# Ordering of ScalarE and VectorE reads of the transposed, normalised activations in PSUM, in the norm stage ahead of the feed-forward products

A Trainium2 kernel in raw Bass, reviewed for correctness before it was run.

## The reference

~~~python
import jax, jax.numpy as jnp
from jax import lax
import numpy as np
D_MODEL = 1024
BATCH = 1
SEQ = 1024
DEPTH = 1
SB_HEADS = 16
SB_HEAD_DIM = 64
SB_WIDTH = SB_HEADS * SB_HEAD_DIM
SB_BLOCK = 128
GLA_HEADS = 4
GLA_KEY_WIDTH = D_MODEL // 2
GLA_VALUE_WIDTH = D_MODEL
GLA_DK = GLA_KEY_WIDTH // GLA_HEADS
GLA_DV = GLA_VALUE_WIDTH // GLA_HEADS
GLA_GATE_RANK = 16
GLA_GATE_TAU = 16.0
GLA_CHUNK = 64
D_FF = -(-8 * D_MODEL // (3 * 256)) * 256
RMS_EPS = 1e-6
IN_SIZES = (SB_WIDTH, SB_WIDTH, SB_WIDTH,
            GLA_KEY_WIDTH, GLA_KEY_WIDTH, GLA_VALUE_WIDTH, GLA_VALUE_WIDTH, GLA_GATE_RANK,
            D_MODEL, D_MODEL)
IN_WIDTH = sum(IN_SIZES)
kernel_name = "hybrid_stickbreak_gla_gated_block"
def rms_norm(x, g):
    xf = x.astype(jnp.float32)
    y = xf * lax.rsqrt(jnp.mean(xf * xf, axis=-1, keepdims=True) + RMS_EPS)
    return (y * g.astype(jnp.float32)).astype(x.dtype)
def stick_breaking_attention(q, k, v):
    b, h, s, dh = q.shape
    nb = s // SB_BLOCK
    scale = dh ** -0.5
    kf = k.astype(jnp.float32)
    vf = v.astype(jnp.float32)
    key_pos = jnp.arange(s)
    def block(i):
        start = i * SB_BLOCK
        qb = lax.dynamic_slice_in_dim(q, start, SB_BLOCK, axis=2).astype(jnp.float32)
        z = jnp.einsum('bhtd,bhsd->bhts', qb, kf) * scale
        q_pos = start + jnp.arange(SB_BLOCK)
        mask = key_pos[None, :] < q_pos[:, None]
        log_not = jnp.where(mask, jax.nn.log_sigmoid(-z), 0.0)
        after = lax.cumsum(log_not, axis=3, reverse=True) - log_not
        w = jnp.where(mask, jnp.exp(jax.nn.log_sigmoid(z) + after), 0.0)
        return jnp.einsum('bhts,bhsd->bhtd', w, vf)
    o = lax.map(block, jnp.arange(nb))
    o = jnp.transpose(o, (1, 0, 3, 2, 4)).reshape(b, s, h * dh)
    return o.astype(v.dtype)
def gla_chunked(q, k, v, log_a):
    b, h, s, dk = q.shape
    dv = v.shape[-1]
    nc = s // GLA_CHUNK
    def to_chunks(t):
        t = t.astype(jnp.float32)
        return jnp.moveaxis(t.reshape(b, h, nc, GLA_CHUNK, t.shape[-1]), 2, 0)
    qc = to_chunks(q * (dk ** -0.5))
    kc = to_chunks(k)
    vc = to_chunks(v)
    gc = to_chunks(log_a)
    causal = jnp.tril(jnp.ones((GLA_CHUNK, GLA_CHUNK), dtype=bool))
    def step(state, inp):
        qi, ki, vi, gi = inp
        cum = jnp.cumsum(gi, axis=2)
        o_inter = jnp.einsum('bhck,bhkv->bhcv', qi * jnp.exp(cum), state)
        diff = cum[:, :, :, None, :] - cum[:, :, None, :, :]
        decay = jnp.where(causal[:, :, None], jnp.exp(jnp.minimum(diff, 0.0)), 0.0)
        scores = jnp.einsum('bhik,bhjk,bhijk->bhij', qi, ki, decay)
        o_intra = jnp.einsum('bhij,bhjv->bhiv', scores, vi)
        last = cum[:, :, -1:, :]
        state = (state * jnp.exp(last[:, :, 0, :])[..., None]
                 + jnp.einsum('bhck,bhcv->bhkv', ki * jnp.exp(last - cum), vi))
        return state, o_inter + o_intra
    state0 = jnp.zeros((b, h, dk, dv), jnp.float32)
    _, o = lax.scan(step, state0, (qc, kc, vc, gc))
    o = jnp.moveaxis(o, 0, 2).reshape(b, h, s, dv)
    return jnp.transpose(o, (0, 2, 1, 3)).astype(v.dtype)
def setup_inputs(seed: int = 0) -> dict:
    key = jax.random.key(seed)
    ks = jax.random.split(key, 16)
    f32 = jnp.float32
    nrm = lambda k, shape, fan_in: jax.random.normal(k, shape, f32) * (fan_in ** -0.5)
    gain = lambda k, shape: 1.0 + 0.02 * jax.random.normal(k, shape, f32)
    return {
        "x": jax.random.normal(ks[0], (BATCH, SEQ, D_MODEL), f32),
        "norm1_g": gain(ks[1], (DEPTH, D_MODEL)),
        "w_in": nrm(ks[2], (DEPTH, D_MODEL, IN_WIDTH), D_MODEL),
        "sb_q_norm_g": gain(ks[3], (DEPTH, SB_HEAD_DIM)),
        "sb_k_norm_g": gain(ks[4], (DEPTH, SB_HEAD_DIM)),
        "gla_gate_w2": nrm(ks[5], (DEPTH, GLA_GATE_RANK, GLA_KEY_WIDTH), GLA_GATE_RANK),
        "gla_gate_b": 0.1 * jax.random.normal(ks[6], (DEPTH, GLA_KEY_WIDTH), f32),
        "gla_out_norm_g": gain(ks[7], (DEPTH, GLA_DV)),
        "w_branch_sb": nrm(ks[8], (DEPTH, SB_WIDTH, D_MODEL), SB_WIDTH),
        "w_branch_gla": nrm(ks[9], (DEPTH, GLA_VALUE_WIDTH, D_MODEL), GLA_VALUE_WIDTH),
        "w_out": nrm(ks[10], (DEPTH, D_MODEL, D_MODEL), D_MODEL),
        "norm2_g": gain(ks[11], (DEPTH, D_MODEL)),
        "w_ffn_gate": nrm(ks[12], (DEPTH, D_MODEL, D_FF), D_MODEL),
        "w_ffn_up": nrm(ks[13], (DEPTH, D_MODEL, D_FF), D_MODEL),
        "w_ffn_down": nrm(ks[14], (DEPTH, D_FF, D_MODEL), D_FF),
    }
def reference(x, norm1_g, w_in, sb_q_norm_g, sb_k_norm_g, gla_gate_w2, gla_gate_b,
              gla_out_norm_g, w_branch_sb, w_branch_gla, w_out, norm2_g,
              w_ffn_gate, w_ffn_up, w_ffn_down):
    b, s, _ = x.shape
    split_points = [int(v) for v in np.cumsum(IN_SIZES)[:-1]]
    for l in range(DEPTH):
        h = rms_norm(x, norm1_g[l])
        proj = h @ w_in[l]
        (sb_q, sb_k, sb_v, gla_q, gla_k, gla_v, gla_r, gla_lr,
         gate_sb, gate_gla) = jnp.split(proj, split_points, axis=-1)
        heads_sb = lambda t: jnp.transpose(t.reshape(b, s, SB_HEADS, SB_HEAD_DIM), (0, 2, 1, 3))
        q_a = heads_sb(rms_norm(sb_q.reshape(b, s, SB_HEADS, SB_HEAD_DIM), sb_q_norm_g[l]).reshape(b, s, SB_WIDTH))
        k_a = heads_sb(rms_norm(sb_k.reshape(b, s, SB_HEADS, SB_HEAD_DIM), sb_k_norm_g[l]).reshape(b, s, SB_WIDTH))
        o_sb = stick_breaking_attention(q_a, k_a, heads_sb(sb_v))
        gate_logit = (gla_lr @ gla_gate_w2[l] + gla_gate_b[l]).astype(jnp.float32)
        log_a = jax.nn.log_sigmoid(gate_logit) / GLA_GATE_TAU
        heads_k = lambda t: jnp.transpose(t.reshape(b, s, GLA_HEADS, GLA_DK), (0, 2, 1, 3))
        v_b = jnp.transpose(gla_v.reshape(b, s, GLA_HEADS, GLA_DV), (0, 2, 1, 3))
        o_b = gla_chunked(heads_k(gla_q), heads_k(gla_k), v_b, heads_k(log_a))
        o_gla = rms_norm(o_b, gla_out_norm_g[l]).reshape(b, s, GLA_VALUE_WIDTH) * jax.nn.silu(gla_r)
        merged = (jax.nn.sigmoid(gate_sb) * (o_sb @ w_branch_sb[l])
                  + jax.nn.sigmoid(gate_gla) * (o_gla @ w_branch_gla[l]))
        x = x + merged @ w_out[l]
        h2 = rms_norm(x, norm2_g[l])
        x = x + (jax.nn.silu(h2 @ w_ffn_gate[l]) * (h2 @ w_ffn_up[l])) @ w_ffn_down[l]
    return x
_drawn_inputs = setup_inputs
def setup_inputs(seed=0):
    import zlib
    import numpy as np
    out = dict(_drawn_inputs(seed))
    spreads = {}
    factors = {'norm1_g': 3.243,
     'sb_q_norm_g': 22.578,
     'sb_k_norm_g': 29.11,
     'gla_gate_b': 3.792,
     'gla_out_norm_g': 8.0,
     'norm2_g': 11.349}
    for name, (base, spread) in spreads.items():
        noise = np.random.default_rng([zlib.crc32(name.encode()), seed]).standard_normal(out[name].shape)
        drawn = base * np.exp(spread * noise) if base else spread * noise
        out[name] = __import__('jax').numpy.asarray(drawn.astype(out[name].dtype))
    for name, factor in factors.items():
        out[name] = (out[name] * factor).astype(out[name].dtype)
    return out
~~~

## The kernel before

This version failed with a data race:

~~~text
PsumBankConflict: PSUM bank conflict (core 0): DVE READ(ff_tr0) and the earlier Activation READ(ff_tr0) both use PSUM bank 0, partitions 0-31, and nothing orders them: the earlier instruction is Activation instruction #892 and engine DVE is only synchronized with Activation instructions through #891. Two engines may not access one 2048-byte PSUM bank within the same 32-partition quadrant at the same time, reads included and whether or not their bytes overlap (here partitions 0-127 on Activation and 0-127 on DVE): the bank is one single-ported RAM per partition and the hardware does not arbitrate. On trn2 the NEFF runs to completion and NRT reports TRAINIUM_NC_ERROR_TYPE_PSUM_COLLISION (NRT_EXEC_COMPLETED_WITH_ERR, code 1004), a colliding read can return corrupted data and a colliding Activation or DVE write is mostly dropped; measured for every pairing of a PE write, an Activation read or write and a DVE read or write in one block, clean across quadrants and across banks. Order the two with a semaphore wait, or put them on different banks. (neuron-cc's scheduler fences such pairs, in a pass concourse does not run; Tile serializes the accesses to each PSUM bank.)
Prior Instruction I-7721 : ACT TensorCopy wait:S[ff_tr_done]>=1 out=[dt.float32r@ff_h0_hi_set:[[2048, 128], [512, 4], [1, 128]]] in=[dt.float32@ff_tr0_set:[[512, 128], [1, 512]]]  update:S[ff_b_high]++1
[cut]
~~~

Parts that the change does not touch are left out, as marked.

~~~python
from contextlib import ExitStack
import numpy as np
import concourse.bass as bass
from concourse import mybir
F32 = mybir.dt.float32
F32R = mybir.dt.float32r
I32 = mybir.dt.int32
BF16 = mybir.dt.bfloat16
ALU = mybir.AluOpType
ACT = mybir.ActivationFunctionType
AX_X = mybir.AxisListType.X
ds = bass.ds
P = 128
S = 1024
D = 1024
KT = D // P
TT = S // P
HALF = 512
NH = S // HALF
EPS = 1e-6
SB_HEADS, SB_DH = 16, 64
PAIRS = SB_HEADS * SB_DH // P
GLA_HEADS, GLA_DK, GLA_DV = 4, 128, 256
LR = 16
TAU = 16.0
FF = 2816
SBQ, SBK, SBV = 0, 1024, 2048
GLQ, GLK, GLV, GLR, GLLR = 3072, 3584, 4096, 5120, 6144
GATE = 6160
# ... lines 30 to 46 left out
class Weights:
    def __init__(self, nc, ctx, name, ring):
        self.nc, self.ring, self.base = nc, ring, 0
        sb = lambda n, dt: ctx.enter_context(nc.sbuf_tensor(f"{name}_{n}", [P, ring, D], dt))
        sem = lambda n: ctx.enter_context(nc.semaphore(f"{name}_{n}"))
        self.ones = ctx.enter_context(nc.sbuf_tensor(f"{name}_ones", [P, 64], F32))
# ... lines 53 to 96 left out
def constants(nc, ctx):
    sb = lambda n, shape, dt: ctx.enter_context(nc.sbuf_tensor(n, shape, dt))
# ... lines 99 to 102 left out
    made = ctx.enter_context(nc.semaphore("const_made"))
# ... lines 104 to 129 left out
def norm_transposed(nc, c, name, src, x, g_all, ssq, gain, hT, W, following):
# ... lines 131 to 133 left out
    with ExitStack() as ctx:
        sb = lambda n, shape, dt=F32: ctx.enter_context(nc.sbuf_tensor(f"{name}_{n}", shape, dt))
        sem = lambda n: ctx.enter_context(nc.semaphore(f"{name}_{n}"))
# ... lines 137 to 139 left out
        bank = [ctx.enter_context(nc.psum_tensor(f"{name}_t{i}", [P, 4, P], F32)) for i in range(4)]
# ... lines 141 to 150 left out
        with nc.Block() as block:
            @block.sync
            def _(sp):
                for i in range(TT if src is not None else 1):
                    if src is not None:
                        sp.dma_start(x[:, i, :], src[i * P:(i + 1) * P, :]).then_inc(x_loaded[i], 16)
                    if i == 0:
                        sp.dma_start(g_all[:], gain[0].partition_broadcast(P)).then_inc(g_loaded, 16)
                for n, w in enumerate(following):
                    W.load(sp, 0, n, w)
            @block.scalar
# ... lines 162 to 226 left out
SLOTS = 32
SCORE_SLOT = [0, 1, 2, 3, 4, 5, 6, 7, 9, 11, 12, 13, 14, 15, 16, 17]
SCORE_STEPS = [(hh, tb) for hh in range(2) for tb in range(TT)]
WEIGHT_STEPS = [(hh, g, j) for hh in range(2) for g in range(NH) for j in range(4 * g + 4)]
WEIGHT_SLOT = 7
NSC, NWT = len(SCORE_STEPS), len(WEIGHT_STEPS)
STACKS = 12
SB_CHAIN = 22
LAST_GATES = 3
SB_TILES = 3 + 4 * (PAIRS - 1) + LAST_GATES
LAST_LATER = 2
MS_SLOT = [6, 10, 13, 17]
V_SLOT = [25, 27]
SPREAD_SLOT = [14, 18]
def stick_breaking(nc, c, hT, w_in, qk_gains, osb_t, gates_t, W, following, ot, ot_out):
    with ExitStack() as ctx:
        sb = lambda n, shape, dt: ctx.enter_context(nc.sbuf_tensor(f"sb_{n}", shape, dt))
        ps = lambda n, shape: ctx.enter_context(nc.psum_tensor(f"sb_{n}", shape, F32))
        sem = lambda n: ctx.enter_context(nc.semaphore(f"sb_{n}"))
# ... lines 246 to 266 left out
        G = [ps(f"g{h}", [P, HALF]) for h in range(NH)]
        Z = [ps(f"z{b}", [P, S]) for b in range(2)]
        T = ps("t", [P, HALF])
        O = ps("o", [P, HALF])
# ... lines 271 to 304 left out
        with nc.Block() as block:
# ... lines 306 to 379 left out
            def _(pe):
                pe.sem_inc(av_done, 2)
                pe.sem_inc(t_done, NWT)
                def fill(it_units, step, eighth, use):
# ... lines 384 to 388 left out
                    ins = project_part(nc, G[half][:], W.tile(step), hT, half, part, 4)
# ... lines 390 to 700 left out
GLA_SLOTS = 48
CHUNKS = S // P
LEVELS = 8
GLA_UNITS = 6
GLA_TILES = GLA_UNITS * (GLA_HEADS + 1)
GLA_TASKS = 9
GLA_T = CHUNKS + 8
GLA_CHAIN = 13
N_MADE = 3 + 3 * (LEVELS - 1) + 1
def linear_attention(nc, c, hT, w_in, w2, gate_b, out_gain, ogla_t, gates_t, W, following):
    with ExitStack() as ctx:
        sb = lambda n, shape, dt=F32: ctx.enter_context(nc.sbuf_tensor(f"gla_{n}", shape, dt))
        ps = lambda n, shape: ctx.enter_context(nc.psum_tensor(f"gla_{n}", shape, F32))
        sem = lambda n: ctx.enter_context(nc.semaphore(f"gla_{n}"))
# ... lines 715 to 723 left out
        X = sb("x", [P, LEVELS - 1, S])
        q_in, k_out = sb("q_in", [P, S]), sb("k_out", [P, S])
        C = sb("c", [P, S])
        E = sb("e", [P, 2, S])
        dec = sb("dec", [P, CHUNKS])
        vt = sb("vt", [P, 2, S])
        V = sb("v", [P, CHUNKS, GLA_DV])
        RT = sb("rt", [P, 2, S])
# ... lines 732 to 738 left out
        G = [ps(f"g{h}", [P, HALF]) for h in range(NH)]
        SC = ps("s", [P, LEVELS, P])
        O = [ps(f"o{b}", [P, HALF]) for b in range(2)]
        ST = ps("st", [P, HALF])
        T = ps("t", [P, HALF])
# ... lines 744 to 767 left out
        N_LAST_GATES = 6
        def blocks(t, half):
            return t.rearrange("p (b a h) -> p b a h", a=2, h=half)
        with nc.Block() as block:
            @block.sync
            def _(sp):
# ... lines 774 to 780 left out
                cols = [(GLQ, GLA_DK), (GLK, GLA_DK), (GLV, GLA_DV), (GLV + P, GLA_DV), (GLR, GLA_DV), (GLR + P, GLA_DV)]
                for n, (col, _) in enumerate(cols):
                    if n >= 2:
                        W.load(sp, 0, n, weight_cols(w_in, col))
                def body(it, last):
                    for n, (col, width) in enumerate(cols):
                        src = GATE + (10 + n) * P if last else it * width + (col + width)
                        W.load(sp, GLA_UNITS * it, GLA_UNITS + n, weight_cols(w_in, src))
# ... lines 789 to 827 left out
            def _(pe):
                def fill(lot, step, eighth, use):
# ... lines 830 to 834 left out
                    ins = project_part(nc, G[half][:], W.tile(step), hT, half, part, 4)
# ... lines 836 to 852 left out
                def low_rank():
                    pe.wait_ge(lr_split, 2)
                    for half in range(NH):
                        pe.wait_ge(g_free[half], 2)
                        steps = [(a, b, k) for a, b in ((lr_hi, hT[0]), (lr_hi, hT[1]), (lr_lo, hT[0])) for k in range(KT)]
                        for n, (a, b, k) in enumerate(steps):
                            ins = nc.tensor.matmul(G[half][0:LR, :], a[:, k, :], b[:, k, half * HALF:(half + 1) * HALF],
                                                   start=(n == 0), stop=(n == len(steps) - 1))
# ... lines 861 to 1172 left out
def merge_and_project(nc, o_t, osb_out, gates_t, weights, w_out, x, y, W, merged, ssq):
    OUTS = TT * NH
    ROUND = 2 * NH + OUTS
    with ExitStack() as ctx:
        sb = lambda n, shape, dt=F32: ctx.enter_context(nc.sbuf_tensor(f"mp_{n}", shape, dt))
        sem = lambda n: ctx.enter_context(nc.semaphore(f"mp_{n}"))
# ... lines 1179 to 1181 left out
        ps = lambda n: ctx.enter_context(nc.psum_tensor(f"mp_{n}", [P, HALF], F32))
# ... lines 1183 to 1203 left out
        with nc.Block() as block:
            @block.sync
            def _(sp):
# ... lines 1207 to 1211 left out
                def prologue():
                    for n, (b, k) in enumerate(row_tiles):
                        if n == TT - 1:
                            sp.wait_ge(osb_out, 16 * (PAIRS + 1))
# ... lines 1216 to 1241 left out
            def _(pool):
                def step(i, u, last):
                    j = 2 * i + u
                    for n, done in enumerate((base(j) - 2, base(j), base(j) + NH)[:1 if last else 3]):
                        W.split(pool, 6 * i, 2 + 3 * u + n, (pe_done, done))
                steps(pool, lambda: None, step)
            @block.scalar
            def _(act):
# ... lines 1250 to 1254 left out
                def prologue():
                    for n, (b, k) in enumerate(row_tiles):
                        act.wait_ge(o_loaded[n % TT], 16 * (n // TT + 1))
                        nc.scalar.copy(parts[b][0][:, k, :], y[:, n % TT, :]).then_inc(hi_done, 1)
# ... lines 1259 to 1271 left out
            def _(dve):
# ... lines 1273 to 1298 left out
                def prologue():
                    for n, (b, k) in enumerate(row_tiles):
                        dve.wait_ge(hi_done, n + 1)
                        nc.vector.tensor_tensor(parts[b][1][:, k, :], y[:, n % TT, :], parts[b][0][:, k, :],
# ... lines 1303 to 1319 left out
            def _(pe):
                def unit(b, lot, n, j):
                    W.take(pe, lot, n)
                    for half in range(NH):
                        pe.wait_ge(acc_free, 4 * j + NH * b + half + 1)
                        project_part(nc, acc[b][half][:], W.tile(n), parts[b], half, 0, 1).then_inc(pe_done, 1)
                def first_unit(b):
                    W.take(pe, 0, b)
                    pe.wait_ge(acc_free, NH * b + NH)
                    w = W.tile(b)
                    for k in range(KT):
                        pe.wait_ge(lo_done, KT * b + k + 1)
                        for half in range(NH):
                            for n, (wp, xp) in enumerate(((0, 0), (0, 1), (1, 0))):
                                ins = nc.tensor.matmul(acc[b][half][:], w[wp][:, k, :],
                                                       parts[b][xp][:, k, half * HALF:(half + 1) * HALF],
# ... lines 1336 to 1341 left out
                def step(i, u, last):
# ... lines 1343 to 1349 left out
                    for o in range(OUTS):
                        rows, cols = slice(o // NH * P, (o // NH + 1) * P), slice((o % NH) * HALF, (o % NH + 1) * HALF)
                        pe.wait_ge(out_free, OUTS * j + o + 1)
                        for q, (m, w) in enumerate(((m_hi, hi), (m_hi, lo), (m_lo, hi))):
                            ins = nc.tensor.matmul(outs[o % 4][:], m[:, rows], w[:, cols], start=(q == 0), stop=(q == 2))
                        ins.then_inc(pe_done, 1)
# ... lines 1356 to 1358 left out
def norm_and_feed_forward(nc, c, ssq, y, gain, w_gate, w_up, w_down, out):
    PAIR = 2 * P
    N = FF // PAIR
    KH = KT // 2
    Q = KH * P
    RING = 6
    NP = 14
    ND = TT * NH
    PP = TT // 2
    SLOTS_PER = NP + 4
    P1, P2, P3, P5, P6, P7, P4 = range(7)
    G, U = 0, 1
    with ExitStack() as ctx:
        sb = lambda n, shape, dt=F32, stack=ctx: stack.enter_context(nc.sbuf_tensor(f"ff_{n}", shape, dt))
        sem = lambda n: ctx.enter_context(nc.semaphore(f"ff_{n}"))
# ... lines 1374 to 1377 left out
        raw_d = sb("raw_d", [P, 2, D])
        s_tmp = [sb(f"s_tmp_{n}", [P, KH, P]) for n in "gu"]
        sb("below_h", [P, TT, D])
        h = [[sb(f"h{op}_{n}", [P, KH, HALF], F32R) for n in ("hi", "lo")] for op in range(7)]
        w_hi = [sb(f"w_hi{i}", [P, KH, P], F32R) for i in range(RING)]
        w_lo = [sb(f"w_lo{i}", [P, KH, P], F32R) for i in range(RING)]
        with ExitStack() as norm:
            xg = sb("xg", [P, 4, D], stack=norm)
            g_all = sb("g_all", [P, D], stack=norm)
            b12 = sb("b12", [P, 2, KH, P], stack=norm)
        y_hi = sb("y_hi", [P, 2, NH, HALF], F32R)
        y_lo = sb("y_lo", [P, 2, NH, HALF], F32R)
        cg = [sb(f"cg{i}", [P, HALF]) for i in range(2)]
        u = [sb(f"u{i}", [P, HALF]) for i in range(2)]
        with ExitStack() as norm:
            tr = [norm.enter_context(nc.psum_tensor(f"ff_tr{i}", [P, KH, P], F32)) for i in range(8)]
        ps = lambda n: ctx.enter_context(nc.psum_tensor(f"ff_{n}", [P, HALF], F32))
        X, Y, A, E = [[ps(f"{n}_{m}") for m in "gu"] for n in ("x", "y", "a", "e")]
        down = [E[0], E[1], A[0], A[1]]
        g_loaded = sem("g_loaded")
        dve_step = sem("dve_step")
        xg_ready = sem("xg_ready")
        tr_done = sem("tr_done")
        b12_kept = sem("b12_kept")
        b_high, b_low = sem("b_high"), sem("b_low")
        t_made, t_high, t_low = sem("t_made"), sem("t_high"), sem("t_low")
        raw_loaded = [sem(f"raw_loaded_{n}") for n in "gud"]
        s_made = sem("s_made")
        w_high, w_ready = sem("w_high"), sem("w_ready")
        gu_done, d_done = sem("gu_done"), sem("d_done")
        kept = sem("kept")
        c_step = sem("c_step")
        sig_ready, y_ready = sem("sig_ready"), sem("y_ready")
        y_high, y_low = sem("y_high"), sem("y_low")
        d_free = sem("d_free")
        out_done = sem("out_done")
        D_TILES = [4, 5, 6, 7, 0, 1, 2, 3]
        D_GROUPS = [(nh, t) for nh in range(NH) for t in D_TILES]
        ROW = {P1: (0, 0), P2: (0, 1), P3: (0, 1), P5: (1, 0), P6: (0, 0), P4: (1, 1)}
        def operand(m, p):
            if p == P7:
                return s_tmp[m][:]
            f, k = ROW[p]
            return raw[m][:, k * KH:(k + 1) * KH, f * P:(f + 1) * P]
        def down_operand(n):
            nh, f = n // 2, n % 2
            return raw_d[:, f, nh * HALF:(nh + 1) * HALF].rearrange("p (k c) -> p k c", k=KH)
        QUADS = [(0, 0), (0, 1), (1, 1), (1, 0)]
        C_GATE, C_UP = (0, 1, 0, 1), (0, 0, 1, 0)
        STEPS = 12
        first = lambda chunk: SLOTS_PER * chunk
        d_first = lambda chunk: SLOTS_PER * chunk + NP
        ring = lambda n: (NP + n) % RING
        with nc.Block() as block:
            @block.sync
            def _(sp):
                def load_pair(m, w, col):
                    sp.dma_start(raw[m][:], w.rearrange("(k p) c -> p k c", p=P)[:, :, ds(col, PAIR)]
                                 ).then_inc(raw_loaded[m], 16)
                def load_down(row):
                    sp.dma_start(raw_d[:], w_down[ds(row, PAIR), :].rearrange("(f p) c -> p f c", p=P)
                                 ).then_inc(raw_loaded[2], 16)
                sp.dma_start(g_all[:], gain[0].partition_broadcast(P)).then_inc(g_loaded, 16)
                load_pair(G, w_gate, 0)
                load_pair(U, w_up, 0)
                sp.wait_ge(t_low, 4 * PP)
                load_down(0)
                with sp.Fori(0, N - 1, 1) as ch:
                    sp.wait_ge(w_ready, first(ch) + NP - 1)
                    load_pair(G, w_gate, ch * PAIR + PAIR)
                    sp.wait_ge(w_ready, first(ch) + NP)
                    load_pair(U, w_up, ch * PAIR + PAIR)
                    sp.wait_ge(w_ready, d_first(ch) + 4)
                    load_down(ch * PAIR + PAIR)
                for n, (nh, t) in enumerate(D_GROUPS):
                    cols = slice(nh * HALF, (nh + 1) * HALF)
                    sp.wait_ge(d_free, 4 + ND * (N - 1) + n + 1)
                    sp.dma_start(out[t * P:(t + 1) * P, cols], y[:, t, cols]).then_inc(out_done, 16)
                sp.wait_ge(out_done, 16 * ND)
            @block.gpsimd
            def _(pool):
                def low(slot, m, p, count):
                    pool.wait_ge(w_high, count)
                    nc.gpsimd.tensor_tensor(w_lo[slot][:], operand(m, p), w_hi[slot][:], ALU.subtract
                                            ).then_inc(w_ready, 1)
                def sums_1(m, ch):
                    (a11, a21, a22) = (raw[m][:, 0:KH, 0:P], raw[m][:, 0:KH, P:PAIR], raw[m][:, KH:KT, P:PAIR])
                    pool.wait_ge(raw_loaded[m], 16 * ch + 16)
                    nc.gpsimd.tensor_tensor(s_tmp[m][:], a11, a21, ALU.subtract).then_inc(s_made, 1)
                    nc.gpsimd.tensor_tensor(a21, a21, a22, ALU.add).then_inc(s_made, 1)
                def sum_2(m, ch):
                    pool.wait_ge(s_made, 8 * ch + 2 * m + 1)
                    nc.gpsimd.tensor_tensor(raw[m][:, 0:KH, 0:P], raw[m][:, KH:KT, P:PAIR], s_tmp[m][:], ALU.subtract
                                            ).then_inc(s_made, 1)
                def sum_4(m, ch):
                    a12 = raw[m][:, KH:KT, 0:P]
                    pool.wait_ge(s_made, 8 * ch + 5 + m)
                    nc.gpsimd.tensor_tensor(a12, a12, raw[m][:, 0:KH, 0:P], ALU.subtract).then_inc(s_made, 1)
                def gate_up(ch, slot, at, norm=lambda pair: None):
                    norm(0)
                    norm(1)
                    for m in (G, U):
                        sums_1(m, ch)
                    norm(2)
                    for n, p in enumerate((P1, P2, P3, P5, P6, P7, P4)):
                        for m in (G, U):
                            low(slot(2 * n + m), m, p, at + 2 * n + m + 1)
                        if p == P2:
                            norm(3)
                            for m in (G, U):
                                sum_2(m, ch)
                            for m in (G, U):
                                sum_4(m, ch)
                def down_low(ch):
                    for n in range(4):
                        pool.wait_ge(w_high, d_first(ch) + n + 1)
                        nc.gpsimd.tensor_tensor(w_lo[ring(n)][:], down_operand(n), w_hi[ring(n)][:], ALU.subtract
                                                ).then_inc(w_ready, 1)
                def norm_low(pair):
                    cols = slice(pair * P, (pair + 1) * P)
                    for n, op in enumerate((P5, P7, P6, P4)):
                        pool.wait_ge(t_high, 4 * pair + n + 1)
                        nc.gpsimd.tensor_tensor(h[op][1][:, :, cols], t_tmp[:, n, :, :], h[op][0][:, :, cols],
                                                ALU.subtract).then_inc(t_low, 1)
                gate_up(0, lambda n: n % RING, 0, norm_low)
                with pool.Fori(0, N - 1, 1) as ch:
                    down_low(ch)
                    gate_up(ch + 1, lambda n: ring(4 + n), first(ch) + SLOTS_PER)
                down_low(N - 1)
            @block.scalar
            def _(act):
                def norm_high(pair):
                    cols = slice(pair * P, (pair + 1) * P)
                    act.wait_ge(tr_done, 4 * pair + 2)
                    if pair >= 2:
                        act.wait_ge(t_made, 4 * (pair - 1))
                    nc.scalar.copy(b12[:, pair % 2, :, :], tr[4 * (pair % 2) + 1][:]).then_inc(b12_kept, 1)
                    for n, (b, op) in enumerate(((0, P1), (2, P2), (3, P3))):
                        act.wait_ge(tr_done, 4 * pair + b + 1)
                        nc.scalar.copy(h[op][0][:, :, cols], tr[4 * (pair % 2) + b][:]).then_inc(b_high, 1)
                    for n, op in enumerate((P5, P7, P6, P4)):
                        act.wait_ge(t_made, 4 * pair + n + 1)
                        nc.scalar.copy(h[op][0][:, :, cols], t_tmp[:, n, :, :]).then_inc(t_high, 1)
                def high(slot, n, ch):
                    m, p = n % 2, n // 2
                    if p == P1 or p == P2 or p == P4:
                        act.wait_ge(raw_loaded[m], 16 * ch + 16)
                    else:
                        act.wait_ge(s_made, 8 * ch + {P3: 7 + m, P5: 2 * m + 2, P6: 5 + m, P7: 2 * m + 1}[p])
                    nc.scalar.copy(w_hi[slot][:], operand(m, p)).then_inc(w_high, 1)
                def down_high(n, ch):
                    act.wait_ge(raw_loaded[2], 16 * ch + 16)
                    nc.scalar.copy(w_hi[ring(n)][:], down_operand(n)).then_inc(w_high, 1)
                def keep(dst, bank):
                    nc.scalar.copy(dst[:], bank[:]).then_inc(kept, 1)
                def sigmoid(q, ch):
                    g = cg[C_GATE[q]][:]
                    if q < 3:
                        act.wait_ge(c_step, STEPS * ch + (3, 8, 11)[q])
                    nc.scalar.activation(g, g if q < 3 else X[G][:], ACT.Sigmoid).then_inc(sig_ready, 1)
                def y_round(q, ch):
                    f, half = QUADS[q]
                    act.wait_ge(y_ready, 4 * ch + q + 1)
                    nc.scalar.copy(y_hi[:, f, half, :], u[C_UP[q]][:]).then_inc(y_high, 1)
                def gate_up(ch, slot):
                    for i in range(NP):
                        act.wait_ge(gu_done, NP * ch + i + 1)
                        if i < 2:
                            keep((cg[0], u[0])[i], X[i])
                        if i == 4:
                            sigmoid(0, ch)
                        if i == 5:
                            y_round(0, ch)
                        if i in (6, 7):
                            keep((cg[0], u[1])[i - 6], Y[i - 6])
                        if i == 8:
                            keep(cg[1], X[G])
                        if i == 9:
                            act.wait_ge(y_low, 4 * ch + 1)
                            keep(u[0], X[U])
                        if i == 10:
                            sigmoid(1, ch)
                            y_round(1, ch)
                        if i == 11:
                            sigmoid(2, ch)
                        if i < 8:
                            high(slot(i + 6), i + 6, ch)
                        elif i < 12:
                            down_high(i - 8, ch)
                        if i == 12:
                            y_round(2, ch)
                            sigmoid(3, ch)
                        if i == 13:
                            y_round(3, ch)
                for pair in range(PP):
                    if pair == 2:
                        for n in range(4):
                            high(n, n, 0)
                    norm_high(pair)
                for n in range(4, RING):
                    high(n, n, 0)
                gate_up(0, lambda n: n % RING)
                with act.Fori(0, N - 1, 1) as ch:
                    for n in range(2):
                        act.wait_ge(gu_done, NP * ch + NP - 1 + n)
                        high(ring(4 + n), n, ch + 1)
                    for n in range(2, 6):
                        act.wait_ge(d_done, ND * ch + 8 * (n // 2))
                        high(ring(4 + n), n, ch + 1)
                    gate_up(ch + 1, lambda n: ring(4 + n))
            @block.vector
            def _(dve):
                chain = Chain(dve, dve_step)
                dve.sem_inc(d_free, 4)
                tt = nc.vector.tensor_tensor
                def scale(s):
                    tile = s // 2 + (s % 2) * PP
                    if s == 0:
                        dve.wait_ge(g_loaded, 16)
                    if s >= 4:
                        dve.wait_ge(tr_done, 4 * (s // 2 - 1))
                    nc.vector.scalar_tensor_tensor(xg[:, s % 4, :], y[:, tile, :], work[:, TT + tile:TT + tile + 1], g_all[:],
                                                   ALU.mult, ALU.mult).then_inc(xg_ready, 1)
                def combine(pair):
                    b11, _, b21, b22 = [tr[4 * (pair % 2) + b][:] for b in range(4)]
                    copied = b12[:, pair % 2, :, :]
                    t1, t3, t2, t4 = [t_tmp[:, n, :, :] for n in range(4)]
                    for n, (o, a, b) in enumerate(((t1, copied, b11), (t3, b22, copied), (t2, b22, t1), (t4, b21, t2))):
                        if n < 2:
                            dve.wait_ge(b12_kept, pair + 1)
                            dve.wait_ge(tr_done, 4 * pair + (2, 4)[n])
                        need(dve, t_low, 4 * (pair - 1) + n + 1)
                        if n >= 2:
                            dve.wait_ge(t_made, 4 * pair + (1, 3)[n - 2])
                        tt(o, a, b, ALU.subtract).then_inc(t_made, 1)
                def low(pair, n):
                    b, op = ((0, P1), (2, P2), (3, P3))[n]
                    cols = slice(pair * P, (pair + 1) * P)
                    dve.wait_ge(b_high, 3 * pair + n + 1)
                    tt(h[op][1][:, :, cols], tr[4 * (pair % 2) + b][:], h[op][0][:, :, cols], ALU.subtract
                       ).then_inc(b_low, 1)
                def done(i, ch):
                    dve.wait_ge(gu_done, NP * ch + i + 1)
                def y_low_part(q, ch):
                    f, half = QUADS[q]
                    dve.wait_ge(y_high, 4 * ch + q + 1)
                    tt(y_lo[:, f, half, :], u[C_UP[q]][:], y_hi[:, f, half, :], ALU.subtract).then_inc(y_low, 1)
                def step(ch, after, o, a, b, op):
                    dve.wait_ge(c_step, STEPS * ch + after)
                    tt(o[:], a[:], b[:], op).then_inc(c_step, 1)
                def hidden(q, ch):
                    dve.wait_ge(sig_ready, 4 * ch + q + 1)
                    tt(u[C_UP[q]][:], u[C_UP[q]][:], cg[C_GATE[q]][:], ALU.mult).then_inc(y_ready, 1)
                def product_done(i, ch, copies):
                    dve.wait_ge(gu_done, NP * ch + i + 1)
                    if copies:
                        dve.wait_ge(kept, 6 * ch + copies)
                def gate_up(ch):
                    product_done(2, ch, 1)
                    tt(cg[0][:], A[G][:], cg[0][:], ALU.add).then_inc(c_step, 1)
                    product_done(3, ch, 2)
                    tt(u[0][:], A[U][:], u[0][:], ALU.add).then_inc(c_step, 1)
                    step(ch, 2, u[0], u[0], cg[0], ALU.mult)
                    hidden(0, ch)
                    y_low_part(0, ch)
                    product_done(8, ch, 5)
                    tt(cg[1][:], Y[G][:], cg[1][:], ALU.add).then_inc(c_step, 1)
                    step(ch, 4, cg[1], E[G], cg[1], ALU.add)
                    product_done(9, ch, 6)
                    tt(u[0][:], Y[U][:], u[0][:], ALU.add).then_inc(c_step, 1)
                    step(ch, 6, u[0], E[U], u[0], ALU.add)
                    step(ch, 7, u[0], u[0], cg[1], ALU.mult)
                    product_done(10, ch, 0)
                    tt(cg[0][:], X[G][:], cg[0][:], ALU.add).then_inc(c_step, 1)
                    hidden(1, ch)
                    y_low_part(1, ch)
                    product_done(11, ch, 0)
                    tt(u[1][:], X[U][:], u[1][:], ALU.add).then_inc(c_step, 1)
                    step(ch, 10, u[1], u[1], cg[0], ALU.mult)
                    hidden(2, ch)
                    y_low_part(2, ch)
                    dve.wait_ge(sig_ready, 4 * ch + 4)
                    tt(cg[1][:], X[G][:], cg[1][:], ALU.mult).then_inc(c_step, 1)
                def add(n, ch):
                    nh, t = D_GROUPS[n]
                    at = y[:, t, nh * HALF:(nh + 1) * HALF]
                    dve.wait_ge(d_done, ND * ch + n + 1)
                    tt(at, down[n % 4][:], at, ALU.add).then_inc(d_free, 1)
                def down_block(ch):
                    dve.wait_ge(gu_done, NP * ch + NP)
                    dve.wait_ge(c_step, STEPS * ch + STEPS)
                    tt(u[0][:], X[U][:], cg[1][:], ALU.mult).then_inc(y_ready, 1)
                    add(0, ch)
                    y_low_part(3, ch)
                    for n in range(1, ND):
                        add(n, ch)
                ms, root = work[:, 0:TT], work[:, TT:2 * TT]
                chain.link(nc.vector.tensor_scalar(ms, ssq[:], 1.0 / D, EPS, ALU.mult, ALU.add))
                rsqrt(nc, chain, ms, root, work[:, 2 * TT:3 * TT])
                for s in range(4):
                    scale(s)
                for pair in range(PP):
                    if pair == PP - 1:
                        low(pair, 0)
                        combine(pair)
                        low(pair, 1)
                        low(pair, 2)
                    else:
                        combine(pair)
                        for n in range(3):
                            low(pair, n)
                    if pair < 2:
                        scale(2 * pair + 4)
                        scale(2 * pair + 5)
                gate_up(0)
                with dve.Fori(0, N - 1, 1) as ch:
                    down_block(ch)
                    gate_up(ch + 1)
                down_block(N - 1)
            @block.tensor
            def _(pe):
                def transposes(pair):
                    if pair >= 2:
                        pe.wait_ge(b_low, 3 * (pair - 1))
                        pe.wait_ge(t_made, 4 * (pair - 1))
                    for b, (s, k0) in enumerate(((0, 0), (1, 0), (0, KH), (1, KH))):
                        pe.wait_ge(xg_ready, 2 * pair + s + 1)
                        for q in range(KH):
                            ins = nc.tensor.transpose(tr[4 * (pair % 2) + b][:, q, :],
                                                      xg[:, (2 * pair + s) % 4, (k0 + q) * P:(k0 + q + 1) * P], c["ident"][:])
                        ins.then_inc(tr_done, 1)
                def multiply(slot, bank, op, start):
                    passes = ((w_hi, 0), (w_hi, 1), (w_lo, 0))
                    for n, (w, part) in enumerate(passes):
                        for k in range(KH):
                            ins = nc.tensor.matmul(bank[:], w[slot][:, k, :], h[op][part][:, k, :],
                                                   start=(start and n == 0 and k == 0), stop=(n == 2 and k == KH - 1))
                    ins.then_inc(gu_done, 1)
                def gate_up(ch, slot, at, norm=False):
                    for n, p in enumerate((P1, P2, P3, P5, P6, P7, P4)):
                        if norm:
                            if n < 3:
                                pe.wait_ge(b_low, 3 * (PP - 1) + n + 1)
                            else:
                                pe.wait_ge(t_low, 4 * (PP - 1) + (1, 3, 3, 4)[n - 3])
                        for m in (G, U):
                            pe.wait_ge(w_ready, at + 2 * n + m + 1)
                            bank = {P1: X, P2: A, P3: E, P5: Y, P6: X, P7: X, P4: X}[p][m]
                            if p == P2:
                                need(pe, d_free, 4 + ND * ch - 1 + m if not norm else 0)
                            if p == P3:
                                need(pe, d_free, 4 + ND * ch - 3 + m if not norm else 0)
                            if p == P6:
                                pe.wait_ge(kept, 6 * ch + 1 + m)
                            if p == P7:
                                pe.wait_ge(kept, 6 * ch + 5 + m)
                            if p == P4:
                                pe.wait_ge(c_step, STEPS * ch + 9 + m)
                            multiply(slot(2 * n + m), bank, p, p in (P1, P2, P3, P5))
                def down_block(ch):
                    for n, (nh, t) in enumerate(D_GROUPS):
                        if n % 8 == 0:
                            pe.wait_ge(w_ready, d_first(ch) + 2 * nh + 2)
                        if n == 0:
                            pe.wait_ge(y_low, 4 * ch + 3)
                        if n == 4:
                            pe.wait_ge(y_low, 4 * ch + 4)
                        pe.wait_ge(d_free, ND * ch + n + 1)
                        rows = slice(t % 4 * P, (t % 4 + 1) * P)
                        for q in range(6):
                            f, kind = q // 3, q % 3
                            a = (y_hi, y_hi, y_lo)[kind][:, f, t // 4, rows]
                            b = (w_hi, w_lo, w_hi)[kind][ring(2 * nh + f)][:].rearrange("p k c -> p (k c)")
                            ins = nc.tensor.matmul(down[n % 4][:], a, b, start=(q == 0), stop=(q == 5))
                        ins.then_inc(d_done, 1)
                for pair in range(PP):
# ... lines 1754 to 1759 left out
def layer(nc, x, norm1_g, w_in, sb_q_norm_g, sb_k_norm_g, gla_gate_w2, gla_gate_b, gla_out_norm_g,
          w_branch_sb, w_branch_gla, w_out, norm2_g, w_ffn_gate, w_ffn_up, w_ffn_down, out):
    scratch = lambda n, rows: nc.dram_tensor(n, [rows, S], F32, kind="Internal").ap()
    osb_t, ogla_t = scratch("osb_t", D), scratch("ogla_t", D)
    gates_t = scratch("gates_t", 2 * D)
    with ExitStack() as ctx:
        sb = lambda stack, n, shape, dt=F32: stack.enter_context(nc.sbuf_tensor(n, shape, dt))
        c = constants(nc, ctx)
        ssq = sb(ctx, "ssq", [P, TT])
        with ExitStack() as branches:
            W = Weights(nc, branches, "w", 2)
            g_all = sb(branches, "g_all", [P, D])
            ot = g_all
            ot_out = branches.enter_context(nc.semaphore("sb_ot_out"))
# ... lines 1774 to 1790 left out
_INS = ["x", "norm1_g", "w_in", "sb_q_norm_g", "sb_k_norm_g", "gla_gate_w2", "gla_gate_b", "gla_out_norm_g",
        "w_branch_sb", "w_branch_gla", "w_out", "norm2_g", "w_ffn_gate", "w_ffn_up", "w_ffn_down"]
def kernel(**inputs):
# ... lines 1794 to 1797 left out
    args = [nc.dram_tensor(n, a.shape, mybir.dt.from_np(a.dtype), kind="ExternalInput").ap()
            for n, a in arrays.items()]
    out = nc.dram_tensor("out", [1, S, D], F32, kind="ExternalOutput").ap()
# ... lines 1801 to 1804 left out
~~~

## The change

The norm stage transposes each pair of token tiles into four PSUM banks. ScalarE rounds three of them into the high parts and keeps the fourth in SBUF, while VectorE forms the four differences needed by the seven-product scheme and the low parts. The change makes VectorE touch a bank only after ScalarE has finished copying it, by replacing the `tr_done` waits in `combine` with waits on `b_high`. ScalarE now copies bank 3 before bank 2, so that the banks are released in the order in which `combine` wants them.

~~~diff
--- before.py
+++ after.py
@@ -1511,9 +1511,9 @@
                     act.wait_ge(tr_done, 4 * pair + 2)
                     if pair >= 2:
                         act.wait_ge(t_made, 4 * (pair - 1))
                     nc.scalar.copy(b12[:, pair % 2, :, :], tr[4 * (pair % 2) + 1][:]).then_inc(b12_kept, 1)
-                    for n, (b, op) in enumerate(((0, P1), (2, P2), (3, P3))):
+                    for b, op in ((0, P1), (3, P3), (2, P2)):
                         act.wait_ge(tr_done, 4 * pair + b + 1)
                         nc.scalar.copy(h[op][0][:, :, cols], tr[4 * (pair % 2) + b][:]).then_inc(b_high, 1)
                     for n, op in enumerate((P5, P7, P6, P4)):
                         act.wait_ge(t_made, 4 * pair + n + 1)
@@ -1604,17 +1604,18 @@
                     t1, t3, t2, t4 = [t_tmp[:, n, :, :] for n in range(4)]
                     for n, (o, a, b) in enumerate(((t1, copied, b11), (t3, b22, copied), (t2, b22, t1), (t4, b21, t2))):
                         if n < 2:
                             dve.wait_ge(b12_kept, pair + 1)
-                            dve.wait_ge(tr_done, 4 * pair + (2, 4)[n])
+                        if n != 2:
+                            dve.wait_ge(b_high, 3 * pair + (1, 2, 0, 3)[n])
                         need(dve, t_low, 4 * (pair - 1) + n + 1)
                         if n >= 2:
                             dve.wait_ge(t_made, 4 * pair + (1, 3)[n - 2])
                         tt(o, a, b, ALU.subtract).then_inc(t_made, 1)
                 def low(pair, n):
                     b, op = ((0, P1), (2, P2), (3, P3))[n]
                     cols = slice(pair * P, (pair + 1) * P)
-                    dve.wait_ge(b_high, 3 * pair + n + 1)
+                    dve.wait_ge(b_high, 3 * pair + (1, 3, 2)[n])
                     tt(h[op][1][:, :, cols], tr[4 * (pair % 2) + b][:], h[op][0][:, :, cols], ALU.subtract
                        ).then_inc(b_low, 1)
                 def done(i, ch):
                     dve.wait_ge(gu_done, NP * ch + i + 1)
~~~

## The check

The check is the build for the chip, then a run in the instruction-level simulator with its race detector on. The run must end, and the outputs must be finite and agree with the reference within bounds. The ways it can end:

A. it passes
B. a data race: two accesses to the same memory (SBUF, PSUM or DRAM) that nothing orders, a PSUM bank conflict among them
C. a semaphore race: a wait that different increments can meet, or an increment or clear that is not ordered with a wait and can change what the wait sees
D. deadlock or hang: instructions wait on each other for ever, whether the build finds the cycle, the simulator stops, or the run times out
E. NaN or inf turns up in an output or on the way
F. wrong values: finite, but they differ from the reference by more than the check allows
G. a read of memory that was never written or still holds another tile's data, or an access out of bounds
H. the build refuses the kernel: no space, an operand or instruction that the hardware rules do not allow, or a check of the builder such as low-precision accumulation
I. the chip stops the program with an error

## The review, before the run

**Banks.** Each `tr[i]` is `[P, KH, P]` fp32, 4·128·4 = 2048 bytes, so each fills one bank. Pair p uses banks 4·(p%2) to 4·(p%2)+3. The Trainium skill's page on PSUM says that two reads by different engines in one bank and quadrant collide, so every ScalarE/VectorE pair of reads needs an order.

**ScalarE against VectorE within a pair (riskiest).** ScalarE now reads tr1 (`b12_kept`), tr0 (`b_high` 3p+1), tr3 (3p+2), tr2 (3p+3).
- `combine` n=0 reads tr0 and waits for 3p+1.
- n=1 reads tr3 and waits for 3p+2.
- n=2 reads tr3 again. It has no `b_high` wait of its own, but follows n=1 on the same queue. ScalarE can only be in tr2 by then, which is another bank.
- n=3 reads tr2 and waits for 3p+3.
- `low` uses `(1, 3, 2)[n]` for tr0, tr2, tr3, which matches the new copy order.
- tr1 is read by ScalarE alone.

In the last pair `low(pair, 0)` runs before `combine` and waits for 3·3+1 = 10, the tr4 copy. This is safe.

**Dropped `tr_done` waits.** VectorE now learns of the transposes through ScalarE, which waits `tr_done, 4 * pair + b + 1` before each copy. For b=3 that is 4p+4, for b=2 it is 4p+3. `scale` keeps its own `tr_done` wait for reuse of `xg`.

**Banks used again.** `transposes(pair)` for pair ≥ 2 waits `b_low, 3 * (pair - 1)` and `t_made, 4 * (pair - 1)`, which covers all VectorE reads of pair−2. VectorE had itself waited for all three `b_high` counts and for `b12_kept`, so ScalarE's reads are covered too.

**Hand-over to the products.** Assuming allocation in order, X, Y, A, E take banks 0–1, 2–3, 4–5, 6–7.
- P1 into X waits `b_low` ≥ 10, after all of pair 2.
- P2 into A waits for 11, after `combine(3)`, so tr4 and tr5 are finished.
- P3 into E waits for 12. `low(3,2)` asks only for `b_high` 11, but `combine` n=3 and `low(3,1)` already waited for 12, so the tr6 copy is covered.
- P5 into Y uses banks finished in pair 2.

The VectorE order of `low` calls is unchanged, so `b_low` 10, 11, 12 still mean P1, P2, P3.

**Deadlock.** ScalarE makes all three `b_high` increments before it waits for `t_made` of the same pair, so `combine` can finish. `combine(3)` needs `t_low` 9–12 from `norm(2)`. GpSimd reaches that after `norm(0)`, `norm(1)` and the sums, which need only the raw loads. `norm(3)` needs `t_high` 13–16, and ScalarE gives these before `high(4)` waits on `s_made`. Scales 4–7 are issued after pairs 0 and 1. No cycle was found.

**SBUF reuse.** `b12` is rewritten after `t_made` ≥ 4(p−1). `t_tmp[n]` is rewritten after `t_low` ≥ 4(p−1)+n+1. `u` and `cg` fall on freed `b12` and `g_all`. ScalarE has passed `t_made` ≥ 16 before its first `keep`.

**Semaphores.** `b_high` and `b12_kept` have only ScalarE as producer, and `t_made` and `b_low` only VectorE. No wait can be met by a rival increment.

**Operands and values.** Each subtraction takes one PSUM input. No destination or operand changed, only order. The sums fit the seven-product scheme, with T4 negated and P4 added.

**Later stage, unreached in the earlier run.** ScalarE's `keep` of Y is 3 and 4, and VectorE waits `kept` 5 and 6. P6 waits `kept` 1+m, P7 5+m, P4 `c_step` 9+m. `sigmoid(3)` reads X[G] before VectorE does, through `sig_ready`. Reuse of A and E waits on `d_free` with matching counts.

**Least trusted place:** `combine` n=2, which has no `b_high` wait of its own, together with the later code that the earlier run never reached.

A 88%, B 5%, C 1%, D 2%, E 0.5%, F 2%, G 0.5%, H 0.5%, I 0.5%.

Forecast: A.

## The result

The version failed with a data race.

~~~text
RaceCondition: Single-core race (core 0)
WRITE(ff_raw_g) without proper synchronization with prior op READ(ff_raw_g) which is Pool instruction #450, but this WRITE is only synchronized with Pool instructions through #449.
Prior Instruction I-7554 :  PL TensorTensor wait:S[ff_w_high]>=1 out=[dt.float32r@ff_w_lo0_set:[[512, 128], [1, 512]]] in=[dt.float32@ff_raw_g_set:[[2048, 128], [256, 4], [1, 128]], dt.float32r@ff_w_hi0_set:[[512, 128], [1, 512]]] op=AluOpType.subtract  update:S[ff_w_ready]++1
Current Instruction I-7570 :  PL TensorTensor wait:S[ff_s_made]>=1 out=[dt.float32@ff_raw_g_set:[[2048, 128], [256, 4], [1, 128]]] in=[dt.float32@ff_raw_g_set+1152:[[2048, 128], [256, 4], [1, 128]], dt.float32@ff_s_tmp_g_set:[[512, 128], [1, 512]]] op=AluOpType.subtract  update:S[ff_s_made]++1
~~~

## The repair

A later version passed the same check. Against the failing version:

~~~diff
--- before.py
+++ after.py
@@ -1458,42 +1458,45 @@
             def _(pool):
                 def low(slot, m, p, count):
                     pool.wait_ge(w_high, count)
                     nc.gpsimd.tensor_tensor(w_lo[slot][:], operand(m, p), w_hi[slot][:], ALU.subtract
                                             ).then_inc(w_ready, 1)
                 def sums_1(m, ch):
                     (a11, a21, a22) = (raw[m][:, 0:KH, 0:P], raw[m][:, 0:KH, P:PAIR], raw[m][:, KH:KT, P:PAIR])
                     pool.wait_ge(raw_loaded[m], 16 * ch + 16)
                     nc.gpsimd.tensor_tensor(s_tmp[m][:], a11, a21, ALU.subtract).then_inc(s_made, 1)
+                    pool.wait_ge(s_made, 8 * ch + 2 * m + 1)
                     nc.gpsimd.tensor_tensor(a21, a21, a22, ALU.add).then_inc(s_made, 1)
-                def sum_2(m, ch):
-                    pool.wait_ge(s_made, 8 * ch + 2 * m + 1)
+                def sum_2(m, ch, at):
+                    pool.wait_ge(s_made, 8 * ch + 2 * m + 2)
+                    pool.wait_ge(w_ready, at + m + 1)
                     nc.gpsimd.tensor_tensor(raw[m][:, 0:KH, 0:P], raw[m][:, KH:KT, P:PAIR], s_tmp[m][:], ALU.subtract
                                             ).then_inc(s_made, 1)
-                def sum_4(m, ch):
+                def sum_4(m, ch, at):
                     a12 = raw[m][:, KH:KT, 0:P]
                     pool.wait_ge(s_made, 8 * ch + 5 + m)
+                    pool.wait_ge(w_ready, at + m + 3)
                     nc.gpsimd.tensor_tensor(a12, a12, raw[m][:, 0:KH, 0:P], ALU.subtract).then_inc(s_made, 1)
                 def gate_up(ch, slot, at, norm=lambda pair: None):
                     norm(0)
                     norm(1)
                     for m in (G, U):
                         sums_1(m, ch)
                     norm(2)
                     for n, p in enumerate((P1, P2, P3, P5, P6, P7, P4)):
                         for m in (G, U):
                             low(slot(2 * n + m), m, p, at + 2 * n + m + 1)
                         if p == P2:
                             norm(3)
                             for m in (G, U):
-                                sum_2(m, ch)
+                                sum_2(m, ch, at)
                             for m in (G, U):
-                                sum_4(m, ch)
+                                sum_4(m, ch, at)
                 def down_low(ch):
                     for n in range(4):
                         pool.wait_ge(w_high, d_first(ch) + n + 1)
                         nc.gpsimd.tensor_tensor(w_lo[ring(n)][:], down_operand(n), w_hi[ring(n)][:], ALU.subtract
                                                 ).then_inc(w_ready, 1)
                 def norm_low(pair):
                     cols = slice(pair * P, (pair + 1) * P)
                     for n, op in enumerate((P5, P7, P6, P4)):
                         pool.wait_ge(t_high, 4 * pair + n + 1)
@@ -1701,24 +1704,26 @@
                     if pair >= 2:
                         pe.wait_ge(b_low, 3 * (pair - 1))
                         pe.wait_ge(t_made, 4 * (pair - 1))
                     for b, (s, k0) in enumerate(((0, 0), (1, 0), (0, KH), (1, KH))):
                         pe.wait_ge(xg_ready, 2 * pair + s + 1)
                         for q in range(KH):
                             ins = nc.tensor.transpose(tr[4 * (pair % 2) + b][:, q, :],
                                                       xg[:, (2 * pair + s) % 4, (k0 + q) * P:(k0 + q + 1) * P], c["ident"][:])
                         ins.then_inc(tr_done, 1)
-                def multiply(slot, bank, op, start):
+                def multiply(slot, bank, op):
+                    start = op in (P1, P2, P3, P5)
                     passes = ((w_hi, 0), (w_hi, 1), (w_lo, 0))
                     for n, (w, part) in enumerate(passes):
                         for k in range(KH):
                             ins = nc.tensor.matmul(bank[:], w[slot][:, k, :], h[op][part][:, k, :],
-                                                   start=(start and n == 0 and k == 0), stop=(n == 2 and k == KH - 1))
+                                                   start=(start and n == 0 and k == 0), stop=(n == 2 and k == KH - 1),
+                                                   skip_group_check=not start)
                     ins.then_inc(gu_done, 1)
                 def gate_up(ch, slot, at, norm=False):
                     for n, p in enumerate((P1, P2, P3, P5, P6, P7, P4)):
                         if norm:
                             if n < 3:
                                 pe.wait_ge(b_low, 3 * (PP - 1) + n + 1)
                             else:
                                 pe.wait_ge(t_low, 4 * (PP - 1) + (1, 3, 3, 4)[n - 3])
                         for m in (G, U):
@@ -1728,19 +1733,19 @@
                                 need(pe, d_free, 4 + ND * ch - 1 + m if not norm else 0)
                             if p == P3:
                                 need(pe, d_free, 4 + ND * ch - 3 + m if not norm else 0)
                             if p == P6:
                                 pe.wait_ge(kept, 6 * ch + 1 + m)
                             if p == P7:
                                 pe.wait_ge(kept, 6 * ch + 5 + m)
                             if p == P4:
                                 pe.wait_ge(c_step, STEPS * ch + 9 + m)
-                            multiply(slot(2 * n + m), bank, p, p in (P1, P2, P3, P5))
+                            multiply(slot(2 * n + m), bank, p)
                 def down_block(ch):
                     for n, (nh, t) in enumerate(D_GROUPS):
                         if n % 8 == 0:
                             pe.wait_ge(w_ready, d_first(ch) + 2 * nh + 2)
                         if n == 0:
                             pe.wait_ge(y_low, 4 * ch + 3)
                         if n == 4:
                             pe.wait_ge(y_low, 4 * ch + 4)
                         pe.wait_ge(d_free, ND * ch + n + 1)
~~~

## Which parts matter

Each of these was run through the same check:

- only the part of the repair at lines 1715 to 1715 (from `start=(start and n == 0 and k == 0), stop=(n == 2 and k == KH - 1))`) of the failing version: failed with a data race, as before

## Why

**The fault.** It lies in the GpSimd weight sums, which the change did not touch. `raw[m]` is combined in place. Three operations on its first quarter, `raw[m][:, 0:KH, 0:P]`, matter here:

- `sums_1` reads it as `a11`.
- `low` for P1 reads it, because `ROW` gives P1 `(0, 0)` and `operand` then returns that quarter.
- `sum_2` overwrites it with `a22 - s_tmp`.

`sum_2` has one wait, `pool.wait_ge(s_made, 8 * ch + 2 * m + 1)`. That count is posted by the first instruction of `sums_1`, which runs before `low` for P1. It orders the read of `s_tmp`, but not the overwrite after the P1 read.

**The message, by count.** In `gate_up(0, ...)` the Pool order is:

1. `norm(0)`, `norm(1)`, the four `sums_1` instructions, then `norm(2)`.
2. `low` for P1 G, P1 U, P2 G and P2 U.
3. `norm(3)`, then `sum_2(G)`.

The prior instruction writes `w_lo0` and waits `w_high` ≥ 1, so it is `low` for P1 G at chunk 0. The current one reads `raw_g` at offset 1152 = 4·256 + 128, which is `a22`, and waits `s_made` ≥ 1, so it is `sum_2(G, 0)`.

"Through #449" fits a path through other engines. `norm_low(3)` waits `t_high` up to 16. ScalarE posted that after `t_made` 16, and `combine(3)` waited for `t_low` 4·2+4 = 12. That is the last instruction of `norm_low(2)`, directly before the P1 G read in Pool order. Nothing tells Pool that the read itself, #450, has finished.

**Why it appeared now.** The earlier run stopped at a VectorE read that conflicted with a ScalarE copy waiting `tr_done` ≥ 1, which is pair 0. `sum_2` comes only after `norm(3)`, so that run ended before reaching it. The repair leaves the new PSUM order alone and the repaired version passes, so that order satisfies the checker.

**What removes it.** `pool.wait_ge(w_ready, at + m + 1)` in `sum_2`, with `at` passed down. Only GpSimd increments `w_ready`, in the order P1 G, P1 U, P2 G, P2 U. At chunk 0, counts 1 and 2 are therefore the two P1 reads. In later chunks `at` is `first(ch) + SLOTS_PER` = 18(ch+1), which equals 14 + 4 increments per finished chunk. This is a real dependency, not a silenced check. That line alone was not run.

**Other lines of the repair.**

- Raising the `s_made` wait in `sum_2` to `2 * m + 2` asks for the second `sums_1` instruction. That one does not touch the overwritten quarter, and it precedes the P1 read in Pool order.
- The wait inside `sums_1` orders the write of `a21` after its read by the instruction before. `at + m + 3` in `sum_4` orders the write of `a12` after the P2 read. The hazard in `sums_1` is of the same kind, but it was not reported.
- The `multiply` edits have nothing to do with this race. The run with only the `start=..., stop=...` line replaced failed with a data race, as before. By its name, `skip_group_check` relaxes a check on accumulation groups.

**Not settled.** No run shows whether the `sums_1` and `sum_4` waits are needed. Nor is it shown why the unordered `a21` write, which comes earlier, was not reported first. Both `a21` and `a12` are also inputs of the instruction that writes them, while `sum_2` does not read its destination. Whether that is the reason is not shown. Whether the repaired waits would pass without `skip_group_check` was not run.

## On a chip

Probably only the checker objects. The Trainium skill's "GPSIMD Engine Reference" says that each Q7 core serves the same 16 partitions of every instruction and starts the next one when it finishes its share, and here the read and the overwrite touch the same partitions, with seven Pool instructions between them at chunk 0 and three in later chunks. The stale data it reports is for partitions of a different core; no chip run of this case is shown.

## The review in hindsight

The step that went wrong is "**SBUF reuse.**". It went through `b12`, `t_tmp`, `u` and `cg`, and left out `raw`, which the kernel rewrites in place, and `s_tmp`. The deadlock paragraph reached `sums_1` and passed over it with "the sums, which need only the raw loads". That answers whether those sums can start, not whether they may overwrite, and `sum_2` is not named.

Program order on GpSimd was thereby taken as sufficient between the P1 read and `sum_2`. Laying `ROW = {P1: (0, 0), ...}` beside `raw[m][:, 0:KH, 0:P]` as the destination in `sum_2` shows the same bytes. The only wait there, `8 * ch + 2 * m + 1`, is met by an increment posted before the read.

The paragraph "Later stage, unreached in the earlier run" rightly saw that the previous failure had hidden later code. It then checked `keep`, `sigmoid` and the `d_free` reuse of PSUM banks, and none of the Pool reads and writes. The least-trusted place also named that unreached code, yet B was given 5%.

Its work on the PSUM banks and the `b_high` counts holds: the repaired version keeps those lines and passes.

## What to carry to other kernels

When a run stopped at its first fault, a fix for that fault exposes code the checker has not yet judged, so review everything after the stopping point as if it were new. For each buffer rewritten in place, list its readers on the writing engine too, and find the wait or explicit drain that shows that the last reader has finished. A wait on an earlier producer orders the inputs but does not protect the destination, and for the overwrite in `sum_2` this checker did not accept program order on GpSimd as a substitute.
